# A change to a kernel

A Trainium2 kernel in Tile. Each change is traced through the code before it is run; then its result is given, and at the end why.

## The inputs

From the reference program:

~~~python
D_MODEL = 1024
BATCH = 1
SEQ = 256
DEPTH = 2
HEAD_DIM = 64
ROPE_DIM = HEAD_DIM // 4
ROPE_THETA = 500000.0
NORM_EPS = 1e-6
Q_BLOCK = 128
SCALE = HEAD_DIM ** -0.5
NEG = -1e30
FORCE = 1e9
NSA_HEADS = 5
CMP_BLOCK = 32
CMP_STRIDE = 16
CMP_HIDDEN = 128
SLC_BLOCK = 64
SLC_TOPN = 16
WIN = 512
DSA_HEADS = 5
IDX_HEADS = 8
IDX_DIM = 32
IDX_ROPE_DIM = IDX_DIM // 4
DSA_TOPK_MAX = 256
DIL_PAIRS = ((128, 1), (512, 4), (2048, 16))
DIL_HEADS_PER_GROUP = 2
DIL_HEADS = len(DIL_PAIRS) * DIL_HEADS_PER_GROUP
DIL_KEYS = DIL_PAIRS[0][0] // DIL_PAIRS[0][1] + 1
D_MIX = (NSA_HEADS + DSA_HEADS + DIL_HEADS) * HEAD_DIM
D_FF = 2816
CONV_WIDTH = 3
IN_SPLITS = (
    NSA_HEADS * HEAD_DIM,
    HEAD_DIM, HEAD_DIM,
    HEAD_DIM, HEAD_DIM,
    HEAD_DIM, HEAD_DIM,
    3 * NSA_HEADS,
    DSA_HEADS * HEAD_DIM, HEAD_DIM, HEAD_DIM,
    IDX_HEADS * IDX_DIM, IDX_DIM, IDX_HEADS,
    DIL_HEADS * HEAD_DIM, DIL_HEADS * HEAD_DIM, DIL_HEADS * HEAD_DIM,
)
def setup_inputs(seed: int = 0) -> dict:
    key = jax.random.key(seed)
    ks = jax.random.split(key, 13)
    nrm = lambda k, shape, scale: jax.random.normal(k, shape, jnp.float32) * scale
    return {
        'x': nrm(ks[0], (BATCH, SEQ, D_MODEL), 1.0),
        'norm1_g': 1.0 + nrm(ks[1], (DEPTH, D_MODEL), 0.01),
        'w_in': nrm(ks[2], (DEPTH, D_MODEL, D_IN), D_MODEL ** -0.5),
        'cmp_pos': nrm(ks[3], (DEPTH, 2, CMP_BLOCK, HEAD_DIM), 0.02),
        'cmp_w1': nrm(ks[4], (DEPTH, 2, CMP_BLOCK * HEAD_DIM, CMP_HIDDEN), (CMP_BLOCK * HEAD_DIM) ** -0.5),
        'cmp_w2': nrm(ks[5], (DEPTH, 2, CMP_HIDDEN, HEAD_DIM), CMP_HIDDEN ** -0.5),
        'w_out': nrm(ks[6], (DEPTH, D_MIX, D_MODEL), D_MIX ** -0.5),
        'norm2_g': 1.0 + nrm(ks[7], (DEPTH, D_MODEL), 0.01),
        'w_up': nrm(ks[8], (DEPTH, D_MODEL, 2 * D_FF), D_MODEL ** -0.5),
        'conv_w': nrm(ks[9], (DEPTH, CONV_WIDTH, D_FF), CONV_WIDTH ** -0.5),
        'conv_b': nrm(ks[10], (DEPTH, D_FF), 0.01),
        'w_down': nrm(ks[11], (DEPTH, D_FF, D_MODEL), D_FF ** -0.5),
        'final_g': 1.0 + nrm(ks[12], (D_MODEL,), 0.01),
    }
def setup_inputs(seed=0):
    import zlib
    import numpy as np
    out = dict(_drawn_inputs(seed))
    spreads = {}
    factors = {'norm1_g': 2.968, 'cmp_pos': 7.3, 'norm2_g': 3.979, 'conv_b': 5.569, 'final_g': 5.769}
    for name, (base, spread) in spreads.items():
        noise = np.random.default_rng([zlib.crc32(name.encode()), seed]).standard_normal(out[name].shape)
        drawn = base * np.exp(spread * noise) if base else spread * noise
        out[name] = __import__('jax').numpy.asarray(drawn.astype(out[name].dtype))
    for name, factor in factors.items():
        out[name] = (out[name] * factor).astype(out[name].dtype)
    return out
~~~

## The kernel

This version passes the check below. Parts that the changes do not touch are left out, as marked.

~~~python
import math
from contextlib import ExitStack, nullcontext
from functools import partial
from itertools import chain, zip_longest
import numpy as np
import concourse.bass as bass
import concourse.tile as tile
from concourse import mybir
from concourse._compat import with_exitstack
F32 = mybir.dt.float32
FR = mybir.dt.float32r
BF = mybir.dt.bfloat16
AF = mybir.ActivationFunctionType
OP = mybir.AluOpType
AX = mybir.AxisListType
L = 256
D = 1024
DEPTH = 2
DFF = 2816
NEG = -1e30
GONE = -3e38
LAG = 3
AHEAD = 5
NST, NHL = 5, 8
EPS = 1e-6
C_TAB, C_CB, C_M01, C_BLK, C_SEL, C_CAUS = 0, 96, 128, 160, 168, 184
CONSTS_W = C_CAUS + 128
B_CAUS, B_DIL = 0, 256
P_N2, P_CB, P_POS, P_CW = 0, 16, 60, 124
PARAMS_W = P_CW + 132
PIECES = ((0, 384), (384, 336), (1103, 360), (719, 384), (1463, 384), (1847, 384), (2231, 384))
W_IN = {c: sum(n for _, n in PIECES[:j]) for j, (c, n) in enumerate(PIECES)}
GROUPS = ((0, 1), (2, 3), (4,), (5, 6), (7,))
CONSTB_W = B_DIL + 6 * 128
def shape_constants():
    def rope(rot):
        inv = 1.0 / (500000.0 ** (np.arange(0, rot, 2, dtype=np.float32) / np.float32(rot)))
        ang = np.arange(L, dtype=np.float32)[:, None] * inv[None, :].astype(np.float32)
        c, s = np.cos(ang).astype(np.float32), np.sin(ang).astype(np.float32)
        return np.concatenate([c, c], 1), np.concatenate([s, -s], 1)
    ch, sh = rope(16)
    ci, si = rope(8)
    tab = np.concatenate([ch, sh, ci, si], 1).reshape(2, 128, 48).transpose(1, 0, 2)
    f = np.zeros((128, CONSTS_W), np.float32)
# ... lines 45 to 64 left out
def trunk(ctx, tc, x, xt, w_in, cmp_w1, cmp_w2, w_out, w_up, w_down, final_g, gains, params, eye, consts_f, consts_b, out):
    nc = tc.nc
    V, S, G, PE = nc.vector, nc.scalar, nc.gpsimd, nc.tensor
    keep = ctx.enter_context(tc.tile_pool(name="keep", bufs=1))
    wst = ctx.enter_context(tc.tile_pool(name="wst", bufs=1))
    act = ctx.enter_context(tc.tile_pool(name="act", bufs=1))
    def banks(es, *layout):
        pools = {r: es.enter_context(tc.tile_pool(name="ps_" + r, bufs=n, space=bass.MemoryType.PSUM,
                                                  reuse_waits="tile")) for r, n in layout}
        return lambda r: pools[r].tile([128, 512], F32, name="b" + r, tag=r)
    turn = [0]
    def evac(o, i):
        turn[0] += 1
        if turn[0] % 2:
            S.copy(o, i)
        else:
            V.tensor_copy(o, i)
    xr = keep.tile([128, 2, D], F32, name="xr")
    ident = keep.tile([128, 128], F32, name="ident")
    cola = keep.tile([128, 16], F32, name="cola")
    nc.scalar.dma_start(cola, gains)
    zero = keep.tile([128, 256], BF, name="zero")
    V.memset(zero, 0.0)
    warm = keep.tile([128, 2], F32, name="warm")
    V.memset(warm, 0.0)
    S.activation(warm, warm, AF.Exp)
    cf = keep.tile([128, CONSTS_W], F32, name="cf")
    cb = keep.tile([128, CONSTB_W], BF, name="cb")
    tab = cf[:, C_TAB:C_TAB + 96].rearrange("p (t c) -> p t c", t=2)
    cbias = cf[:, C_CB:C_CB + 32].rearrange("p (t n) -> p t n", t=2)
    cm01 = cf[:, C_M01:C_M01 + 32].rearrange("p (t n) -> p t n", t=2)
    blk = cf[:80, C_BLK:C_BLK + 5]
    sel = cf[:, C_SEL:C_SEL + 16]
    causf = cf[:, C_CAUS:C_CAUS + 128]
    causw = cb[:, B_CAUS:B_CAUS + 256]
    dilw = [cb[:, B_DIL + g * 256:B_DIL + (g + 1) * 256] for g in range(3)]
    neghalf = keep.tile([128, 2], F32, name="neghalf")
    V.memset(neghalf, -0.5)
    cols = keep.tile([128, PARAMS_W], F32, name="cols")
    gain1 = [cola[:, 8 * i:8 * i + 8] for i in range(DEPTH)]
    gain2 = [cols[:, P_N2 + 8 * i:P_N2 + 8 * i + 8] for i in range(DEPTH)]
    colp = cols[:, P_POS:P_POS + 64].rearrange("p (l c j) -> p l c j", l=DEPTH, c=2)
    def after(ins):
        return tc.issue_after(ins) if ins else nullcontext()
    def weight(src, a, n, then=None, behind=(None, None)):
        st = wst.tile([128, 1024], F32, name="st", tag="st", bufs=NST)
        hl = wst.tile([128, 2048], FR, name="hl", tag="hl", bufs=NHL)
        sv = st[:, :a * n].rearrange("p (a n) -> p a n", a=a)
        hv, lv = (hl[:, z:z + a * n].rearrange("p (a n) -> p a n", a=a) for z in (0, 1024))
        nc.sync.dma_start(st[:, :a * n], src)
        if then:
            then()
        with after(behind[0]):
            S.copy(hv, sv)
        with after(behind[1]):
            V.tensor_sub(lv, sv, hv.bitcast(F32))
        return hv, lv
    def piece(w, o, p, n):
        return w[o:o + p * n].rearrange("(p n) -> p n", n=n)
    def w_in_chunk(i, c0, n, then=(None,) * 4, behind=(None, None)):
        w = piece(w_in[i], W_IN[c0] * D, 4 * 128, 2 * n)
        return [weight(w[h * 128:(h + 1) * 128], 2, n, then[h], behind) for h in range(4)]
    def rms(ss, name):
        ms = keep.tile([128, 2], F32, name=name + "m", tag="ms", bufs=2)
        r = keep.tile([128, 2], F32, name=name, tag="rstd", bufs=2)
        G.tensor_add(ms, ss[:, :, 0], ss[:, :, 1])
        G.tensor_scalar(ms, ms, 1.0 / D, EPS, op0=OP.mult, op1=OP.add)
        G.tensor_tensor(r, ms, neghalf, op=OP.pow)
        return r
    def sumsq(ss, t, n):
        junk = keep.tile([128, 512], BF, name="junk", tag="junk", bufs=1)
        return S.activation(junk, xr[:, t, n * 512:(n + 1) * 512], AF.Square, accum_out=ss[:, t, n:n + 1])
    def new_ssq():
        return keep.tile([128, 2, 2], F32, name="ssq", tag="ssq", bufs=2)
    def transposed(bank, src, gain, hi, lo, k0, nk, role="t"):
        b = bank(role)
        for j in range(nk):
            for t in range(2):
                PE.transpose(b[:, j * 256 + t * 128:j * 256 + (t + 1) * 128],
                             src[:, t, (k0 + j) * 128:(k0 + j + 1) * 128], ident)
        h, l = (z[k0 // 4][:, k0 % 4:k0 % 4 + nk, :] for z in (hi, lo))
        for j in range(nk):
            g = gain[:, k0 + j:k0 + j + 1]
            bj = b[:, j * 256:(j + 1) * 256]
            l0 = S.activation(h[:, j, :], bj, AF.Copy, scale=g)
            l1 = V.scalar_tensor_tensor(l[:, j, :], bj, g, h[:, j, :].bitcast(F32), op0=OP.mult, op1=OP.subtract)
        return l0, l1
    def act_half():
        z = act.tile([128, 4, 2, L], FR, name="ahl", tag="ahl", bufs=3)
        return z[:, :, 0, :], z[:, :, 1, :], z
    def act_pair():
        return tuple(zip(act_half(), act_half()))
    def mm3(b, ahi, alo, whi, wlo, first, last):
        PE.matmul(b, ahi, whi, start=first, stop=False)
        PE.matmul(b, ahi, wlo, start=False, stop=False)
        return PE.matmul(b, alo, whi, start=False, stop=last)
    for i in range(DEPTH):
        with ExitStack() as es:
            if i == 0:
                bank = banks(es, ("t", 2), ("d", 2), ("s", 2), ("o", 2))
            else:
                bank = banks(es, ("d", 2), ("s", 2), ("t", 2), ("o", 2))
            pj = es.enter_context(tc.tile_pool(name="pj", bufs=1, reuse_waits="tile"))
            tmp = es.enter_context(tc.tile_pool(name="tmp", bufs=2, reuse_waits="tile"))
            w2 = pj.tile([128, 2, 64], F32, name="w2")
            first = second = None
            if i == 0:
                def idle(n):
                    b = bank("d")
                    for j in range(n):
                        PE.matmul(b[:, :256], zero[:, 0:128], zero, start=j == 0, stop=j == n - 1)
                idle(20)
                xq = [tmp.tile([128, 2, L], F32, name="xq", tag="P", bufs=5) for _ in range(4)]
                nc.sync.dma_start(xq[0].rearrange("p k t -> p (k t)"), xt[0])
                ssq = new_ssq()
                hhi, hlo, hhl = act_pair()
                first, second = [], []
                def later_loads(j):
                    if j < 3:
                        nc.sync.dma_start(xq[j + 1].rearrange("p k t -> p (k t)"), xt[j + 1])
                    elif j == 3:
                        nc.sync.dma_start(ident, eye)
                    elif j == 5:
                        for t in range(2):
                            nc.sync.dma_start(xr[:, t, :], x[0, t * 128:(t + 1) * 128, :])
                    elif j == 7:
                        nc.sync.dma_start(cf, consts_f)
                for j in range(8):
                    if j < 4:
                        for b in range(2):
                            k = 2 * j + b
                            g, h = gain1[0][:, k:k + 1], hhi[k // 4][:, k % 4, :]
                            S.activation(h, xq[j][:, b], AF.Copy, scale=g)
                            V.scalar_tensor_tensor(hlo[k // 4][:, k % 4, :], xq[j][:, b], g, h.bitcast(F32),
                                                   op0=OP.mult, op1=OP.subtract)
                    c, n = PIECES[j // 4]
                    w = piece(w_in[0], W_IN[c] * D, 4 * 128, 2 * n)[j % 4 * 128:(j % 4 + 1) * 128]
                    (first, second)[j // 4].append(weight(w, 2, n, partial(later_loads, j)))
            rstd = None
            rs8, rs16, rsh = (pj.tile([128, 2], F32, name=f"rs{j}") for j in range(3))
            def squares():
                for t in range(2):
                    sumsq(ssq, t, 0)
                    junk = pj.tile([128, 512], BF, name="junkv", tag="selb")
                    xs = xr[:, t, 512:D]
                    V.scalar_tensor_tensor(junk, xs, 1.0, xs, op0=OP.mult, op1=OP.mult, accum_out=ssq[:, t, 1:2])
            def scales():
                nonlocal rstd
                rstd = rms(ssq, "rstd")
                for r, f in ((rs8, -0.125), (rs16, 0.0625), (rsh, 0.5)):
                    last = G.tensor_scalar(r, rstd, f, None, op0=OP.mult)
                with after(last.ins):
                    if i == 0:
                        nc.gpsimd.dma_start(cols, params)
                    nc.gpsimd.dma_start(w2, cmp_w2[i].rearrange("h (c d) -> h c d", c=2))
                    if i == 0:
                        nc.gpsimd.dma_start(cb, consts_b)
            def project(c0, n, done, wh=None, role="d", lag=LAG):
                wh = wh or w_in_chunk(i, c0, n)
                bs = [bank(role), bank(role)]
                for half in range(4):
                    for t in range(2):
                        for k in range(2):
                            kk = half * 2 + k
                            q = slice(t * 128, (t + 1) * 128)
                            newest[0] = mm3(bs[t][:, :n], hhi[kk // 4][:, kk % 4, q], hlo[kk // 4][:, kk % 4, q],
                                wh[half][0][:, k, :], wh[half][1][:, k, :], kk == 0, kk == 7)
                        yield
                for t in range(2):
                    f = done(t, bs[t])
                    if f:
                        later.append([lag + t, f])
                yield
            dense, later, newest = [], [], [None]
            def fill(n=1000):
                while n and (dense or later):
                    n -= 1
                    for e in later:
                        e[0] -= 1
                    while later and later[0][0] <= 0:
                        later.pop(0)[1]()
                    while dense:
                        try:
                            next(dense[0])
                            break
                        except StopIteration:
                            dense.pop(0)
            def a_put(o, b, r, t):
                S.activation(o, b, AF.Copy, scale=r[:, t:t + 1])
            def v_put(o, b, r, t):
                V.tensor_scalar(o, b, r[:, t:t + 1], None, op0=OP.mult)
            def rope(src, dst, hw, t, e=None, twice=False):
                e = e or G
                o = 0 if hw == 8 else 32
                n = list(src.shape[:-1]) + [2 * hw]
                x1 = [slice(None)] * (len(n) - 1)
                cs, sn = tab[:, t, o:o + 2 * hw], tab[:, t, o + 2 * hw:o + 4 * hw]
                for _ in range(len(n) - 2):
                    cs, sn = cs[:, None], sn[:, None]
                p = tmp.tile(n, F32, name="rp", tag="rp")
                q = tmp.tile(n, F32, name="rq", tag="rq")
                at = lambda z, a, b: z[tuple(x1 + [slice(a, b)])]
                e.tensor_mul(p, at(src, 0, 2 * hw), cs.to_broadcast(n))
                e.tensor_mul(q, at(src, 0, 2 * hw), sn.to_broadcast(n))
                for a, b in ((0, hw), (hw, 0)):
                    u, v = at(p, a, a + hw), at(q, b, b + hw)
                    d = dst[..., a:a + hw]
                    if twice:
                        u, v = (z[:, :, None, :].to_broadcast(list(d.shape)) for z in (u, v))
                    e.tensor_add(d, u, v)
            def heads(ap, nh, d=64):
                return ap.rearrange("p (h d) -> p h d", h=nh, d=d)
            def turned(ins):
                b = bank("t")
                for j, src in enumerate(ins):
                    PE.transpose(b[:, j * 128:(j + 1) * 128], src, ident)
                return heads(b, 4, 128)[:, :len(ins), :]
            def scores(groups, qk):
                bs = [bank("s") for _ in groups]
                for j in range(max(map(len, groups))):
                    for b, segs in zip(bs, groups):
                        for t, h, o, nk in segs[j:j + 1]:
                            qa, ka = qk(t, h, nk)
                            PE.matmul(b[:, o:o + nk], qa, ka, start=True, stop=True)
                return bs
            def softmax_group(b, P, segs, mask, nm, den, col):
                for t, h, o, nk in segs:
                    c = slice(col(t, h), col(t, h) + 1)
                    V.tensor_tensor_reduce(P[:, o:o + nk], b[:, o:o + nk], mask(t, h), 1.0, 3e38, op0=OP.add,
                                           op1=OP.min, accum_out=nm[:, c])
                    S.activation(P[:, o:o + nk], P[:, o:o + nk], AF.Exp, bias=nm[:, c], scale=-1.0,
                                 accum_out=den[:, c])
            def split(o, src):
                S.copy(o[0], src)
                V.tensor_sub(o[1], src, o[0].bitcast(F32))
            def turn_P(P, n, tag="T"):
                b = bank("t")
                for j in range(n):
                    PE.transpose(b[:, j * 128:(j + 1) * 128], P[:, j * 128:(j + 1) * 128], ident)
                T = tmp.tile([128, 4, 128], F32, name="T", tag=tag, bufs={"T": 4, "P": 5}[tag])
                evac(T[:, :n, :], heads(b, 4, 128)[:, :n, :])
                return T
            def in_a_row(todo):
                last = None
                for product in chain(*zip_longest(*todo)):
                    if product:
                        with after(last):
                            last = product().ins
# ... lines 313 to 318 left out
                def product(t, hs, mv, j, nb):
                    c, p = hs[0] // 2, 64 - 64 * (hs[0] % 2)
                    return PE.matmul(acc[c // 2][p:p + 64, c % 2:c % 2 + len(hs), t, :], vv[:, 2, j, :], mv,
                                     start=t == 1 and j == 0, stop=t == 0)
# ... lines 323 to 328 left out
            def slot(t, h):
                return (h // 2, h % 2) if h < 4 or t else (2, 1)
            def pairs(src, t):
                o = 256 if t else 192
                return [src[:, 0:128], src[:, 128:256], src[:, o:o + 128]]
            def runs_of(segs):
                r = []
                for t, h, o, nk in segs:
                    if r and r[-1][0] == t and r[-1][1][0] // 4 == h // 4:
                        r[-1][1].append(h)
                    else:
                        r.append((t, [h], o, nk // 128))
                return r
            m0 = act_half()[:2]
            vv = pj.tile([128, 3, 2, 64], F32, name="vv")
            PI = pj.tile([128, 2, 360], F32, name="PI")
            def put_i(t, b):
                a_put(PI[:, t, 64:352], b[:, 64:352], rstd, t)
                a_put(vv[:, 2, t, :], b[:, 0:64], rstd, t)
                v_put(PI[:, t, 352:360], b[:, 352:360], rs16, t)
                rope(heads(PI[:, t, 64:352], 9, 32), heads(PI[:, t, 64:352], 9, 32), 4, t)
            ik = pj.tile([128, L], FR, name="ik")
            selb = pj.tile([128, 2, 256], BF, name="selb", tag="selb")
            def indexer_keys():
                kd = tmp.tile([128, 2, 4, 32], F32, name="kd", tag="Q", bufs=3)
                S.copy(kd, PI[:, :, None, 320:352].to_broadcast([128, 2, 4, 32]))
                b = bank("t")
                for t in range(2):
                    PE.transpose(b[:, t * 128:(t + 1) * 128], kd[:, t].rearrange("p a d -> p (a d)"), ident)
                S.copy(ik, b[:, :256])
                for p in (32, 96):
                    V.tensor_sub(ik[p:p + 32, :], b[p:p + 32, :256], ik[p:p + 32, :].bitcast(F32))
                yield
            def indexer(t):
                nk = 128 * (t + 1)
                per = 512 // nk
                acc = pj.tile([128, nk], F32, name=f"acc{t}")
# ... lines 366 to 368 left out
                for g in range(2):
                    qd = tmp.tile([128, 4, 4, 32], F32, name="qd", tag="Q", bufs=3)
# ... lines 371 to 375 left out
                    iq = tmp.tile([128, 512], FR, name="iq", tag="iq", bufs=1)
                    S.copy(iq, b)
                    V.tensor_sub(iq[64:128, :], b[64:128, :], iq[64:128, :].bitcast(F32))
                    for h0 in range(0, 4, per):
                        b = bank("s")
                        for j in range(per):
                            PE.matmul(b[:, j * nk:(j + 1) * nk], iq[:, (h0 + j) * 128:(h0 + j + 1) * 128], ik[:, :nk],
                                      start=True, stop=True)
                        r = tmp.tile([128, 512], F32, name="rel", tag="Q", bufs=3)
                        S.activation(r, b, AF.Relu)
                        for j in range(per):
                            h = 352 + 4 * g + h0 + j
                            V.scalar_tensor_tensor(acc, r[:, j * nk:(j + 1) * nk], PI[:, t, h:h + 1], acc,
                                                   op0=OP.mult, op1=OP.add)
                        yield
                for k in range(8):
                    m8 = tmp.tile([128, 8], F32, name="m8", tag="m8")
                    V.max(m8, acc)
                    V.match_replace(acc, m8, acc, GONE)
                    if k % 2:
                        yield
                V.tensor_scalar(selb[:, t, :nk], acc, GONE, -NEG, op0=OP.not_equal, op1=OP.mult)
                V.tensor_tensor(selb[:, t, nk - 128:nk], selb[:, t, nk - 128:nk], causw[:, 128:256], op=OP.max)
            qbT = pj.tile([128, 2, 4, 128], F32, name="qbT")
            kbT = qbT[:, :, 3, :]
            def put_b(t, b):
                PB = tmp.tile([128, 448], F32, name="PB", tag="PX")
                a_put(PB[:, 0:320], b[:, 0:320], rs8, t)
                v_put(heads(PB[:, 320:448], 2), b[:, None, 320:384].to_broadcast([128, 2, 64]), rstd, t)
                rope(heads(PB, 7), heads(PB, 7), 8, t)
                return lambda: evac(qbT[:, t], turned(pairs(PB, t) + [PB[:, 320:448]]))
            PA = pj.tile([128, 2, 512], F32, name="PA", tag="PA")
            qcT = pj.tile([128, 2, 3, 128], F32, name="qcT", tag="qcT")
            qrT = pj.tile([128, 2, 5, 128], FR, name="qrT", tag="qrT")
            def put_a0(t, b):
                QR = tmp.tile([128, 5, 2, 64], F32, name="QR", tag="PX")
                a_put(QR, heads(b[:, 0:320], 5)[:, :, None, :].to_broadcast([128, 5, 2, 64]), rs8, t)
                v_put(PA[:, t, 0:320], b[:, 0:320], rs8, t)
                v_put(PA[:, t, 320:512].rearrange("p (a d) -> p a d", d=64)[:, 0:3:2, :],
                      b[:, None, 320:384].to_broadcast([128, 2, 64]), rstd, t)
                rope(QR[:, :, 0], QR, 8, t, V, twice=True)
                def rest():
                    evac(qcT[:, t], turned(pairs(PA[:, t], t)))
                    for h, n in ((0, 3), (3, 2)):
                        b = turned([QR[:, h + j].rearrange("p a d -> p (a d)") for j in range(n)])
                        d = qrT[:, t, h:h + n, :]
                        S.copy(d, b)
                        V.tensor_sub(d[64:128], b[64:128], d[64:128].bitcast(F32))
                return rest
            PV = pj.tile([128, 2, 256], F32, name="PV")
            ksw = pj.tile([128, 2, 2, 2, 128], FR, name="ksw")
            gate = pj.tile([128, 2, 15], F32, name="gate")
            u2 = [pj.tile([128, 128], F32, name=f"u2{c}") for c in range(2)]
            def put_a1(t, b):
                v_put(PA[:, t, 384:448], b[:, 0:64], rstd, t)
                ab = b[:, 64:320].rearrange("p (a c d) -> p a c d", a=2, c=2)
                pv = PV[:, t].rearrange("p (a c d) -> p a c d", a=2, c=2)
                a_put(pv, ab[:, :, 0:1, :].to_broadcast([128, 2, 2, 64]), rstd, t)
                rope(pv, pv, 8, t, V)
                a_put(vv[:, 0:2, t, :], ab[:, :, 1, :], rstd, t)
                S.activation(gate[:, t], b[:, 320:335], AF.Tanh, scale=rsh[:, t:t + 1])
                def rest():
                    b = turned([PA[:, t, 320:448], PA[:, t, 384:512], PV[:, t, 0:128], PV[:, t, 128:256]])
                    for c in range(2):
                        for p in range(2):
                            q = slice(64 * p, 64 * p + 64)
                            V.tensor_copy(u2[c][q, t * 64:(t + 1) * 64], b[q, (c + p) % 2, p::2])
                    split([ksw[:, z, :, t, :] for z in range(2)], b[:, 2:4, :])
                return rest
            qT = pj.tile([128, 2, 3, 128], F32, name="qdT")
            kT = pj.tile([128, 3, 2, 128], F32, name="kdT")
            vd = pj.tile([128, 2, 384], F32, name="vd")
            def put_qk(r, dst):
                def put(t, b):
                    P_ = tmp.tile([128, 384], F32, name="PC", tag="PX")
                    a_put(P_, b[:, :384], r(), t)
                    rope(heads(P_, 6), heads(P_, 6), 8, t)
                    return lambda: evac(dst(t), turned([P_[:, a * 128:(a + 1) * 128] for a in range(3)]))
                return put
            dense += [project(0, 384, put_a0, first, lag=LAG + 3 * (i == 0)),
                      project(384, 336, put_a1, second, role="s", lag=LAG + 2 * (i == 0)),
                      project(1103, 360, put_i),
                      project(719, 384, put_b),
                      project(1463, 384, put_qk(lambda: rs8, lambda t: qT[:, t])),
                      project(1847, 384, put_qk(lambda: rstd, lambda t: kT[:, :, t, :])),
                      project(2231, 384, lambda t, b: a_put(vd[:, t, :], b[:, :384], rstd, t))]
            if i == 0:
                squares()
            scales()
            fill(18 + AHEAD + 2 * (i == 0))
            V.tensor_scalar(gate, gate, 0.5, 0.5, op0=OP.mult, op1=OP.add)
            gt = gate.rearrange("p t (h c) -> p t h c", c=3)
            oa = []
            def accumulator():
                return [bank("o").rearrange("p (c t q) -> p c t q", c=2, t=2) for _ in range(2)]
            def compressed():
                raw2 = []
                for c in range(2):
                    r = pj.tile([128, 17, 16], F32, name=f"raw{c}", tag=f"raw{c}")
                    G.memset(r[:, 0:16, 15], 0.0)
                    G.memset(r[:, 16], 0.0)
                    V.tensor_tensor(r[:, 0:16, 0:15],
                                    bass.AP(tensor=u2[c].tensor, offset=u2[c].offset,
                                            ap=[u2[c].ap[0], [1, 16], [8, 15]]),
                                    colp[:, i, c, :, None].to_broadcast([128, 16, 15]), op=OP.add)
                    raw2.append(r.rearrange("p j n -> p (j n)"))
                hs_ = []
                for c in range(2):
                    w1 = wst.tile([128, 16, 128], F32, name="w1", tag="hl", bufs=NHL)
                    nc.sync.dma_start(w1.rearrange("p j h -> p (j h)"), cmp_w1[i, c])
                    hb = bank("o")
# ... lines 487 to 490 left out
                    o = tmp.tile([128, 128], F32, name="hsum", tag="hsum")
# ... lines 492 to 494 left out
                for c in range(2):
                    PE.matmul(hb[:, c * 16:(c + 1) * 16], hs_[c], sel, start=True, stop=True)
                yield
                hx = pj.tile([128, 32], F32, name="hx")
                V.tensor_copy(hx, hb[:, :32])
                h3 = pj.tile([128, 32], F32, name="h3")
                V.tensor_mul(h3, hx, hx)
                V.tensor_scalar(h3, h3, 0.044715, 1.0, op0=OP.mult, op1=OP.add)
                V.tensor_mul(h3, h3, hx)
                S.activation(h3, h3, AF.Tanh, scale=math.sqrt(2.0 / math.pi))
                V.tensor_scalar(hx, hx, 0.5, None, op0=OP.mult)
                hid = pj.tile([128, 2, 16], F32, name="hid")
                V.scalar_tensor_tensor(hid.rearrange("p c n -> p (c n)"), h3, 1.0, hx, op0=OP.add, op1=OP.mult)
                vb = bank("o")
                w2k = pj.tile([128, 2, 64], F32, name="w2k")
                G.tensor_copy(w2k, w2[:, 0, None, :].to_broadcast([128, 2, 64]))
                PE.matmul(vb[:, 0:16], w2k.rearrange("p a d -> p (a d)"), hid[:, 0, :], start=True, stop=True)
                hr = pj.tile([128, 5, 16], F32, name="hr")
                V.tensor_copy(hr, hid[:, 1, None, :].to_broadcast([128, 5, 16]))
                PE.matmul(vb[:80, 64:128], hr.rearrange("p h n -> p (h n)"), w2[:, 1, :], start=True, stop=True)
                kbd = pj.tile([128, 2, 16], F32, name="kbd")
                V.memset(kbd, 0.0)
                V.tensor_copy(kbd[0:64, 0, :], vb[0:64, 0:16])
                V.tensor_copy(kbd[64:128, 1, :], vb[64:128, 0:16])
                vbd = pj.tile([80, 5, 64], F32, name="vbd")
                V.tensor_tensor(vbd, vb[:80, None, 64:128].to_broadcast([80, 5, 64]),
                                blk[:, :, None].to_broadcast([80, 5, 64]), op=OP.mult)
                yield
                sb = bank("s")
                for t in range(2):
                    for h2 in range(3):
                        o = t * 80 + h2 * 32
                        k2 = kbd.rearrange("p a n -> p (a n)") if h2 < 2 else kbd[:, slot(t, 4)[1], :]
                        PE.matmul(sb[:, o:o + k2.shape[1]], qcT[:, t, h2, :], k2, start=True, stop=True)
                sc = pj.tile([128, 2, 5, 16], F32, name="sc")
                V.tensor_tensor(sc, sb[:, :160].rearrange("p (t h n) -> p t h n", t=2, h=5),
                                cbias[:, :, None, :].to_broadcast([128, 2, 5, 16]), op=OP.add)
                cm = pj.tile([128, 2, 5], F32, name="cm")
                V.tensor_reduce(cm, sc, axis=AX.X, op=OP.min)
                V.tensor_tensor(sc, sc, cm[:, :, :, None].to_broadcast([128, 2, 5, 16]), op=OP.subtract)
                S.activation(sc, sc, AF.Exp, scale=-1.0)
                V.tensor_tensor(sc, sc, cm01[:, :, None, :].to_broadcast([128, 2, 5, 16]), op=OP.mult)
                cden = pj.tile([128, 2, 5], F32, name="cden")
                V.tensor_reduce(cden, sc, axis=AX.X, op=OP.add)
                V.tensor_scalar(cden, cden, 1e-30, None, op0=OP.max)
                cfac = pj.tile([128, 2, 5], F32, name="cfac")
                V.reciprocal(cfac, cden)
                V.tensor_mul(cfac, cfac, gt[:, :, :, 0])
                V.tensor_tensor(sc, sc, cfac[:, :, :, None].to_broadcast([128, 2, 5, 16]), op=OP.mult)
                yield
                pcT = pj.tile([80, 2, 128], F32, name="pcT")
# ... lines 546 to 550 left out
                for c in range(3):
                    w = vbd.rearrange("p h d -> p (h d)")[:, c * 128:min(c * 128 + 128, 320)]
                    PE.matmul(oa[0][c // 2][:w.shape[1], c % 2].rearrange("p t c -> p (t c)"), w,
                              pcT.rearrange("p t c -> p (t c)"), start=c != 1, stop=False)
                yield
            def caus_bias(t, h):
                return causw[:, 0 if t else 128:256]
            def indexed(acc):
                nm = pj.tile([128, 12], F32, name="nm")
                den, rec = (pj.tile([128, 4, 3], F32, name=z) for z in ("den", "rec"))
                def qk(t, h, nk):
                    j, p = slot(t, h)
                    return qbT[64 * p:64 * p + 64, t, j, :], kbT[64 * p:64 * p + 64, :nk // 128, :]
                def part(ps):
                    values_t([(segs, turn_P(P, sum(z[3] for z in segs) // 128)) for segs, P in ps], acc)
                ready = []
                for g, segs in enumerate(G5):
# ... lines 568 to 570 left out
                    P = tmp.tile([128, 512], F32, name="P", tag="P", bufs=5)
                    softmax_group(bs[g % 2], P, segs, lambda t, h: selb[:, t, :128 * (t + 1)], nm,
                                  den.rearrange("p g j -> p (g j)"), lambda t, h: at[t, h])
                    n = len(segs)
                    V.reciprocal(rec[:, g, :n], den[:, g, :n])
                    for j, (t, h, o, nk) in enumerate(segs):
                        V.tensor_scalar(P[:, o:o + nk], P[:, o:o + nk], rec[:, g, j:j + 1], None, op0=OP.mult)
                    yield
                    ready.append((segs, P))
# ... lines 580 to 584 left out
            def both():
                nm, den, rec = (pj.tile([128, 8, 4], F32, name=z) for z in ("nms", "dens", "recs"))
                GN = [[(1, 0)], [(1, 1)], [(1, 2)], [(1, 3)], [(1, 4)], [(0, 4)], [(0, 0), (0, 1)], [(0, 2), (0, 3)]]
                ready = []
                def values():
# ... lines 590 to 597 left out
                    def product(t, h, j, mv):
                        return PE.matmul(oa[0][h // 4][64 * (h % 2):64 * (h % 2) + 64, h // 2 % 2, t, :],
                                         vv[:, j // (t + 1), j % (t + 1), :], mv, start=False,
                                         stop=(t, h, j) in ((0, 0, 1), (0, 1, 1), (1, 4, 3)))
                    in_a_row([[partial(product, *r) for r in z] for z in todo[::-1]])
                    yield
                for g, segs in enumerate(GN):
                    b = bank("s")
                    P = tmp.tile([128, 512], F32, name="P", tag="P", bufs=5)
                    for x, (t, h) in enumerate(segs):
                        for z in range(2):
                            if t:
                                o, k = b, ksw[:, z].rearrange("p a t c -> p (a t c)")
                            else:
                                o, k = heads(b[:, x * 256:x * 256 + 256], 2, 128), ksw[:, z, :, 0, :]
                            PE.matmul(o, qrT[:, t, h, :], k, start=z == 0, stop=z == 1)
                    n = 0
                    for x, (t, h) in enumerate(segs):
                        for a in range(2):
                            nk = 128 * (t + 1)
                            o = slice(x * 256 + a * nk, x * 256 + (a + 1) * nk)
                            V.tensor_tensor_reduce(P[:, o], b[:, o], caus_bias(t, h), 1.0, 3e38, op0=OP.add,
                                                   op1=OP.min, accum_out=nm[:, g, n:n + 1])
                            S.activation(P[:, o], P[:, o], AF.Exp, bias=nm[:, g, n:n + 1], scale=-1.0,
                                         accum_out=den[:, g, n:n + 1])
                            n += 1
                    V.reciprocal(rec[:, g, :n], den[:, g, :n])
                    t, h = segs[0]
                    V.tensor_mul(rec[:, g, :n].rearrange("p (h c) -> p h c", c=2),
                                 rec[:, g, :n].rearrange("p (h c) -> p h c", c=2), gt[:, t, h:h + n // 2, 1:3])
                    for k in range(n):
                        o = slice(k * 128 * (t + 1), (k + 1) * 128 * (t + 1))
                        V.tensor_scalar(P[:, o], P[:, o], rec[:, g, k:k + 1], None, op0=OP.mult)
                    ready.append((segs, P))
                    yield
                    if g % 4 == 3:
                        yield from values()
            xs_ = chain(compressed(), both())
            ys_ = chain(indexer_keys(), indexer(1), indexer(0))
            for n, _ in enumerate(xs_):
                fill(2)
                if n:
                    next(ys_, None)
            for _ in ys_:
                fill(1)
            split([z[:, 0:2, :] for z in m0], oa[0][0].rearrange("p c t q -> p c (t q)"))
            split([z[0:64, 2, :] for z in m0], oa[0][1][0:64, 0].rearrange("p t q -> p (t q)"))
            ob = accumulator()
            for _ in indexed(ob):
                fill(1)
            fill()
            m1 = act_half()[:2]
            ob = [o.rearrange("p c t q -> p c (t q)") for o in ob]
            split([z[64:128, 2:4, :] for z in m0], ob[0][64:128])
# ... lines 652 to 656 left out
            def out_part(*groups):
                ks = sum(groups, ())
                for n in range(2):
                    bs, ws = [bank("d"), bank("d")], {}
                    def products(t, g):
                        q = slice(t * 128, (t + 1) * 128)
                        for k in g:
                            mm3(bs[t], mhi[k // 4][:, k % 4, q], mlo[k // 4][:, k % 4, q], ws[g][0][:, k - g[0]],
                                ws[g][1][:, k - g[0]], k == ks[0], k == ks[-1])
                    for g in groups:
                        ws[g] = weight(piece(w_out[i], (8 * n + g[0]) * 128 * 512, 128, len(g) * 512), len(g), 512)
                        if g in groups[:-2]:
                            for t in range(2):
                                products(t, g)
                            yield
                    for t in range(2):
                        for g in groups[-2:]:
                            products(t, g)
                        xs = xr[:, t, n * 512:(n + 1) * 512]
                        V.tensor_tensor(xs, bs[t], xs, op=OP.add)
                        yield
            dense.append(out_part(*GROUPS[:3]))
            nm = pj.tile([128, 12], F32, name="nmd")
            den = pj.tile([128, 12], F32, name="dend")
            ob = accumulator()
            Pd = [pj.tile([128, 2, 384], F32, name=f"Pd{g}", tag=z) for g, z in enumerate(("PA", "qcT", "qrT"))]
            def qk(t, h, nk):
                p = 64 * (h % 2)
                return qT[p:p + 64, t, h // 2, :], kT[p:p + 64, h // 2, :nk // 128, :]
            def dil_bias(t, h):
                return dilw[h // 2][:, 0 if t else 128:256]
            for g in range(3):
                two = [[(0, h, 0, 128), (1, h, 128, 256)] for h in (2 * g, 2 * g + 1)]
# ... lines 690 to 692 left out
            mm_ = pj.tile([128, 2, 2], F32, name="mmd")
            V.tensor_reduce(mm_, nm4, axis=AX.X, op=OP.min)
            fac = pj.tile([128, 2, 3, 2], F32, name="facd")
# ... lines 696 to 698 left out
            zz = pj.tile([128, 2, 3, 2], F32, name="zz")
            V.tensor_mul(zz, fac, den.rearrange("p (t g h) -> p t g h", t=2, g=3))
            zs = pj.tile([128, 2, 2], F32, name="zs")
            V.tensor_reduce(zs, zz.rearrange("p t g h -> p t h g"), axis=AX.X, op=OP.add)
            V.reciprocal(zs, zs)
            V.tensor_tensor(fac, fac, zs[:, :, None, :].to_broadcast([128, 2, 3, 2]), op=OP.mult)
            fill(1)
            Ts = []
            for g in range(3):
                for p in range(2):
                    for t, z in ((0, slice(0, 128)), (1, slice(128, 384))):
                        x, r = Pd[g][:, p, z], fac[:, t, g, p:p + 1]
                        if t:
                            S.activation(x, x, AF.Copy, scale=r)
                        else:
                            V.tensor_scalar(x, x, r, None, op0=OP.mult)
                Ts.append([turn_P(Pd[g][:, p], 3, "TP"[(2 * g + p) // 4]) for p in range(2)])
            def product(g, p, j):
                h = 2 * g + p
                return PE.matmul(ob[g // 2][64 * p:64 * p + 64, g % 2, j:2, :], vd[:, j, h * 64:(h + 1) * 64],
                                 Ts[g][p][:, 2 * j:2 + j, :], start=j == 0, stop=j == 1)
# ... lines 720 to 722 left out
            split([z[:, 3, :] for z in m1], ob[1][:, 0])
            fill()
            dense.append(out_part(*GROUPS[3:]))
            fill(2)
            hhi, hlo, hhl = act_pair()
            def half2(n):
                for k0 in (0, 2):
                    last = transposed(bank, xr, gain2[i], hhi, hlo, 4 * n + k0, 2)
                for t in range(2):
                    sumsq(ssq, t, n)
                return [z.ins for z in last]
            ready = half2(0)
            fill()
            half2(1)
            rstd = rms(ssq, "rstd2")
            R = keep.tile([128, 2, L], F32, name="R", tag="R", bufs=1)
            b = bank("t")
            for t in range(2):
                PE.matmul(b[:, t * 128:(t + 1) * 128], rstd[:, t:t + 1].to_broadcast([128, 128]), ident,
                          start=True, stop=True)
            S.copy(R[:, 0, :], b[:, :256])
            G.tensor_copy(R[:, 1, :], R[:, 0, :])
            R = R.rearrange("p a c -> p (a c)")
        with ExitStack() as es:
            order = ("n0", "n1", "u0", "u1") if i == 0 else ("n0", "u0", "n1", "u1")
            bank = banks(es, *((r, 2) for r in order))
            mp = es.enter_context(tc.tile_pool(name="mp", bufs=2, reuse_waits="tile"))
            dn = {}
            NF = DFF // 256
            hs = {}
            def up(f):
                wh = {}
                for au, h in ((0, 0), (1, 0), (0, 1), (1, 1)) if f == 0 else ((0, 0), (0, 1), (1, 0), (1, 1)):
                    wh[au, h] = weight(w_up[i, f, au, h], 4, 256, behind=ready if (f, h) == (0, 1) else (None, None))
                wd = [weight(w_down[i, (2 * f + s) * 128:(2 * f + s + 1) * 128, :], 1, 1024) for s in range(2)]
                order = [(au, s, range(8)) for au in range(2) for s in range(2)]
                if f == 0:
                    order = [(au, s, ks) for ks in (range(4), range(4, 8)) for s in range(2) for au in range(2)]
                bs, sums = {}, [mp.tile([128, 2, L], F32, name=n, tag=n) for n in ("sa", "su")]
                for au, s, ks in order:
# ... lines 763 to 770 left out
                    if ks[-1] == 7:
                        cross = mp.tile([128, L], F32, name="cross", tag="cross", bufs=4)
                        S.copy(cross, o[:, L:])
                        V.tensor_tensor(sums[au][:, s], o[:, :L], cross, op=OP.add)
                        if s == 1 and au == 0:
                            a = mp.tile([128, 512], F32, name="a", tag="a")
                            V.tensor_mul(a, sums[0].rearrange("p s t -> p (s t)"), R)
                c = mp.tile([128, 512], F32, name="c", tag="c")
# ... lines 779 to 786 left out
                th = mp.tile([128, 512], F32, name="th", tag="th")
# ... lines 788 to 790 left out
                u = mp.tile([128, 2, L], F32, name="u", tag="u")
                h_hi = mp.tile([128, 2, L], FR, name="h_hi", tag="h_hi")
                h_lo = mp.tile([128, 2, L], FR, name="h_lo", tag="h_lo")
# ... lines 794 to 801 left out
            def down(fs, which, part=slice(0, 512), into=None):
                for n, t in which:
                    f1 = NF - 3 if i == DEPTH - 1 and (n, t) == (1, 1) and into is None else NF - 1
                    for f in fs:
                        h_hi, h_lo, wd = hs[f]
                        for s in range(2):
                            wh, wl = wd[s]
                            q, c = slice(t * 128, (t + 1) * 128), slice(n * 512 + part.start, n * 512 + part.stop)
                            mm3(dn[n, t] if into is None else into, h_hi[:, s, q], h_lo[:, s, q], wh[:, 0, c], wl[:, 0, c],
                                f == (0 if into is None else fs[0]) and s == 0, f == f1 and s == 1)
            def add(n, t, part=slice(0, 512), b=None):
                xs = xr[:, t, n * 512 + part.start:n * 512 + part.stop]
                V.tensor_tensor(xs, dn[n, t] if b is None else b, xs, op=OP.add)
                return xs
# ... lines 816 to 839 left out
            fg = wst.tile([128, D], F32, name="fg", tag="st", bufs=NST)
            nc.gpsimd.dma_start(fg, bass.AP(tensor=final_g.tensor, offset=final_g.offset, ap=[[0, 128], [1, D]]))
            add(1, 1)
            for t in range(2):
                m = [keep.tile([128, 1], F32, name=f"fin{j}{t}") for j in range(3)]
                sq = keep.tile([128, 3], F32, name=f"fins{t}")
                r = keep.tile([128, 1], F32, name=f"finr{t}")
                y = mp.tile([128, D], F32, name="y", tag="y", bufs=2)
                pieces = [(0, 0, 512), (1, 0, 512)] if t == 0 else [(0, 0, 512), (1, 0, 256), (1, 256, 512)]
                for j, (n, a, b) in enumerate(pieces):
# ... lines 850 to 854 left out
                    junk = keep.tile([128, 512], BF, name="junk", tag="junk", bufs=1)
# ... lines 856 to 888 left out
def kernel(**inputs):
# ... lines 890 to 896 left out
    for name, a in given:
        arrays[f"in_{name}_dram"] = a
        args.append(nc.dram_tensor(f"in_{name}_dram", a.shape, mybir.dt.from_np(a.dtype), kind="ExternalInput").ap())
    args.append(nc.dram_tensor("out_0_dram", (1, L, D), F32, kind="ExternalOutput").ap())
# ... lines 901 to 905 left out
~~~

## The check

Each version is built for the chip and then run in the instruction-level simulator with its race detector on. The run must end, and the outputs must be finite and agree with the reference within bounds. A version can fail by a data race, a semaphore race, a deadlock, NaN or inf, wrong values, a read of memory that it has not written, or a refusal by the build. The simulator fills memory that was never written with NaN and refuses most reads of bytes that still belong to an earlier tile. Tile gives a tile its slot at its first write; tiles of one tag take their slots in the order in which the code first writes them, while other ready work may be reordered; a deadlock over slots is found when the kernel is built.

## Change 1, to the kernel above

~~~diff
--- before.py
+++ after.py
@@ -106,7 +106,7 @@
     colp = cols[:, P_POS:P_POS + 64].rearrange("p (l c j) -> p l c j", l=DEPTH, c=2)
     def after(ins):
         return tc.issue_after(ins) if ins else nullcontext()
-    def weight(src, a, n, then=None, behind=(None, None)):
+    def weight(src, a, n, then=None, behind=(None, None), summed=False):
         st = wst.tile([128, 1024], F32, name="st", tag="st", bufs=NST)
         hl = wst.tile([128, 2048], FR, name="hl", tag="hl", bufs=NHL)
         sv = st[:, :a * n].rearrange("p (a n) -> p a n", a=a)
@@ -116,6 +116,10 @@
             then()
         with after(behind[0]):
             S.copy(hv, sv)
+        if summed:
+            S.activation(lv, sv, AF.Copy, scale=-1.0)
+            nc.gpsimd.dma_start(hl[:, 1024:1024 + a * n].bitcast(F32), st[:, :a * n], accum_op=OP.add)
+            return hv, lv
         with after(behind[1]):
             V.tensor_sub(lv, sv, hv.bitcast(F32))
         return hv, lv
@@ -123,7 +127,7 @@
         return w[o:o + p * n].rearrange("(p n) -> p n", n=n)
     def w_in_chunk(i, c0, n, then=(None,) * 4, behind=(None, None)):
         w = piece(w_in[i], W_IN[c0] * D, 4 * 128, 2 * n)
-        return [weight(w[h * 128:(h + 1) * 128], 2, n, then[h], behind) for h in range(4)]
+        return [weight(w[h * 128:(h + 1) * 128], 2, n, then[h], behind, c0 > 1103 or c0 == 719) for h in range(4)]
     def rms(ss, name):
         ms = keep.tile([128, 2], F32, name=name + "m", tag="ms", bufs=2)
         r = keep.tile([128, 2], F32, name=name, tag="rstd", bufs=2)
@@ -413,7 +417,7 @@
                 v_put(PA[:, t, 0:320], b[:, 0:320], rs8, t)
                 v_put(PA[:, t, 320:512].rearrange("p (a d) -> p a d", d=64)[:, 0:3:2, :],
                       b[:, None, 320:384].to_broadcast([128, 2, 64]), rstd, t)
-                rope(QR[:, :, 0], QR, 8, t, V, twice=True)
+                rope(QR[:, :, 0], QR, 8, t, V if i else G, twice=True)
                 def rest():
                     evac(qcT[:, t], turned(pairs(PA[:, t], t)))
                     for h, n in ((0, 3), (3, 2)):
@@ -431,7 +435,7 @@
                 ab = b[:, 64:320].rearrange("p (a c d) -> p a c d", a=2, c=2)
                 pv = PV[:, t].rearrange("p (a c d) -> p a c d", a=2, c=2)
                 a_put(pv, ab[:, :, 0:1, :].to_broadcast([128, 2, 2, 64]), rstd, t)
-                rope(pv, pv, 8, t, V)
+                rope(pv, pv, 8, t, V if i else G)
                 a_put(vv[:, 0:2, t, :], ab[:, :, 1, :], rstd, t)
                 S.activation(gate[:, t], b[:, 320:335], AF.Tanh, scale=rsh[:, t:t + 1])
                 def rest():
@@ -462,7 +466,7 @@
             if i == 0:
                 squares()
             scales()
-            fill(18 + AHEAD + 2 * (i == 0))
+            fill(18 + AHEAD)
             V.tensor_scalar(gate, gate, 0.5, 0.5, op0=OP.mult, op1=OP.add)
             gt = gate.rearrange("p t (h c) -> p t h c", c=3)
             oa = []
@@ -627,7 +631,10 @@
                                  rec[:, g, :n].rearrange("p (h c) -> p h c", c=2), gt[:, t, h:h + n // 2, 1:3])
                     for k in range(n):
                         o = slice(k * 128 * (t + 1), (k + 1) * 128 * (t + 1))
-                        V.tensor_scalar(P[:, o], P[:, o], rec[:, g, k:k + 1], None, op0=OP.mult)
+                        if k % 2:
+                            S.activation(P[:, o], P[:, o], AF.Copy, scale=rec[:, g, k:k + 1])
+                        else:
+                            V.tensor_scalar(P[:, o], P[:, o], rec[:, g, k:k + 1], None, op0=OP.mult)
                     ready.append((segs, P))
                     yield
                     if g % 4 == 3:
~~~

### Trace

1. The diff, hunk by hunk.
- `weight` gains `summed=False`.
- With `summed`, the lo half of the `hl` tile (tag `hl`, 8 slots) is written by `S.activation(lv, sv, AF.Copy, scale=-1.0)`. It is then added to by a Pool-queue DMA from `st` (tag `st`, 5 slots).
- `w_in_chunk` passes `c0 > 1103 or c0 == 719`.
- `put_a0`'s rope (tiles `rp`, `rq`, `QR`) moves from V to G for i = 0.
- `put_a1`'s rope (`PV`) moves from V to G for i = 0.
- `fill(18 + AHEAD + 2 * (i == 0))` becomes `fill(18 + AHEAD)`. It touches no tile itself, only how many generator steps and deferred calls run before the next code.
- In `both`, odd k scale `P` on S in place of V.

2. `summed`, arithmetic. `S.copy(hv, sv)` rounds sv into a float32r tile. The second activation writes a float32r view too, so it produces the rounded value with the sign flipped, -hv. The DMA adds the fp32 source, giving sv - hv, which is what `V.tensor_sub(lv, sv, hv.bitcast(F32))` gave. Shapes: a = 2 and n = 384, so `hl[:, 1024:1792]` against `st[:, :768]`, both [128, 768] fp32. The c0 values selected are 719, 1463, 1847 and 2231, all of width 384; 1103 keeps the old path.

3. `summed`, legality. The Trainium skill's DMA page ties accumulate during DMA to SWDGE, and this DMA is on `nc.gpsimd`. Source and destination are both F32 after the bitcast, so there is no cast. The destination names each element once. That page also warns that an accumulating DMA must be ordered against other accesses of the same bytes. The writer before it is the activation on `lv`, the readers after it are the `mm3` matmuls on `whi, wlo`. All go through the same tile, so Tile's tracking puts semaphores on both sides. The final bytes are deposited through an F32 view and read as float32r; whether the builder objects to a producer that is not rounding is not stated by the Trainium skill, so this stays a small open risk.

4. `summed`, slots. `st` is now also held until the DMA has read it. A chunk takes four `st` and four `hl` tiles. The DMA waits on its own load and activation, and the activation only on an `hl` slot released by earlier matmuls. No printed dependency runs from those earlier matmuls to this later DMA. No cycle is found.

5. Ropes on G. `tab` is in SBUF (`cf`). In `put_a0` the source is `QR`, in `put_a1` it is `pv`, a view of `PV`; `rp` and `rq` are SBUF. No operand is in PSUM, so GpSimd may take them. Both ropes read `cf`, loaded by `later_loads(7)`, traced earlier. In place on `pv`: p and q are computed from `pv` before `tensor_add(d, u, v)` writes it, tile dependencies intact. This closes.

6. The fill count, run by hand for i = 0. A `project` yields 4 halves x 2 t = 8 times; its ninth `next` calls `done` for t = 0, 1, appends `[lag + t, f]` to `later`, and yields. The tenth `next` raises StopIteration, and within the same fill step `while dense` goes to the next generator. So each project costs 9 steps.
- Steps 1 to 9: `put_a0`. Lag is `LAG + 3 * (i == 0)` = 6, so after step 9 `later` has 6 and 7.
- Each step first decrements every entry. The two `put_a0` rests fire at steps 15 and 16.
- Steps 10 to 18: `put_a1`. Lag is `LAG + 2 * (i == 0)` = 5, so after step 18 `later` has 5 (t = 0) and 6 (t = 1).
- Steps 19, 20, 21, 22, 23 decrement: 4/5, 3/4, 2/3, 1/2, 0/1. At step 23 the t = 0 rest fires; the t = 1 entry stands at 1.

7. Old limit for i = 0: 18 + 5 + 2 = 25, so step 24 fired the t = 1 rest. New limit: 23. The loop `while n and (dense or later)` stops after step 23 with `put_a1`'s `rest` for t = 1 still in `later`. For i = 1 the lag is 3, entries 3 and 4 fire at steps 21 and 22, inside 23, so layer 1 is unaffected.

8. Does anything run that rest before its outputs are read? After `fill` come the `gate` scaling and `oa`. `gate` is written in `put_a1` itself, not in `rest`, so it is complete for both t. Then `for n, _ in enumerate(xs_)` advances `xs_` before the body's `fill(2)`. The first advance runs `compressed()` up to its first `yield`.

9. That segment contains the `V.tensor_tensor(r[:, 0:16, 0:15], bass.AP(tensor=u2[c].tensor, ..., ap=[u2[c].ap[0], [1, 16], [8, 15]]), ...)`. Element indices run from 0 to 15 + 8 x 14 = 127, all 128 columns of `u2[c]`. The writer is `V.tensor_copy(u2[c][q, t * 64:(t + 1) * 64], b[q, (c + p) % 2, p::2])` inside `rest`. With t = 0 it writes columns 0 to 63; columns 64 to 127 come only from the t = 1 call. That call is traced in the later `fill(2)`, so in program order the read precedes the write. Tile's dependencies follow traced order: it sees a write-after-read there and holds the copy back until after the read.

10. Could `u2` hold something harmless? `u2` is allocated in `pj` just above `put_a1`, with no memset printed; the code between its allocation and the first `compressed` advance is fully printed and has no other writer. In layer 0 the `pj` pool is freshly opened, so the bytes of columns 64 to 127 were never written by this tile. The left-out lines 487 to 494 in `compressed` come after the read and cannot help.

11. Other rest outputs. `ksw[:, :, :, 1]` is written by the same delayed rest, but `both` starts only after `compressed`'s yields, with several `fill(2)` calls in between, so it is written first. `qcT` and `qrT` come from the `put_a0` rests, fired at 15 and 16.

12. The `both` hunk. `S.activation(..., AF.Copy, scale=rec[:, g, k:k + 1])` uses a [128, 1] SBUF scale and fp32 SBUF data in place, after the reciprocal and gate product on V, ordered through `rec`. For segments with n = 2, k = 1 covers columns 256 to 511 when t = 1; for n = 4, k = 1 and 3 cover 128-wide pieces. The V and S slices are disjoint. This closes.

13. Weighing. The `u2` read in layer 0 occurs on every schedule, because trace order fixes it before the write. It is met before any later effect of the new weight path on outputs. The NaN fill would otherwise carry into `raw`, the compression matmuls and onward, but the first event is the read of never-written columns 64 to 127. The float32r producer question is a lesser, unsettled risk of a build refusal. The forecast is a failure by a read of unwritten memory.

Verdict before the run: it reads memory that it has not written, or goes out of bounds (chance of passing: 3 in 100).

### Result

The version read memory that it had not written, or went out of bounds.

~~~text
RuntimeError: Attempt to read data for sbuf tensor u20_204 (id: 54) accessed memory that's partially uninitialized
~~~

## Trying a fix

Step 9 of the trace found this fault. The name `u20_204` is likely `u2[0]`, the tile `u20`: in layer 0 its columns 64 to 127 are still unwritten when `compressed` reads all 128, which fits "partially uninitialized". The shortened `fill(18 + AHEAD)` set it off; the t = 1 `rest` must fall due by step 23.

~~~diff
--- before.py
+++ after.py
@@ -458,5 +458,5 @@
                 return put
             dense += [project(0, 384, put_a0, first, lag=LAG + 3 * (i == 0)),
-                      project(384, 336, put_a1, second, role="s", lag=LAG + 2 * (i == 0)),
+                      project(384, 336, put_a1, second, role="s", lag=LAG + (i == 0)),
                       project(1103, 360, put_i),
                       project(719, 384, put_b),
~~~

With lag 4 the entries after step 18 are 4 and 5, so the two `put_a1` rests run at steps 22 and 23, the last inside `fill(18 + AHEAD)`. Both halves of `u2` are then written before `compressed` reads them. Each rest takes one "t" bank, of which two exist, and the later order is that of layer 1, so a new slot deadlock is unlikely. The accumulating DMA into float32r tiles remains the main risk, now run further. Chance of passing: 80 in 100.

The patched version passed the check.

The patch moves only the two `put_a1` rests in layer 0, and with it the refused read of `u20_204`, by its name `u2[0]`, is gone. The pass thus agrees with the count that puts both rests before the `compressed` read. The patched version was not run on a chip. The patch cures the fault and keeps every hunk of the change. It gives up one fill step between `put_a1` and each of its rests in layer 0. One more step in `fill(18 + AHEAD)` for layer 0 would be another place to mend. No run tested a hunk alone.

## Why change 1 failed

The deciding rule is Tile's, applied to the order that the code gives: Tile orders accesses as they are traced, so a read traced first is never made to wait for a later write. Before the change, `2 * (i == 0)` made the layer 0 fill 25 steps long and so protected the read. On a chip (not run) half of `u2[0]` and `u2[1]` would hold leftover bytes and spoil the layer 0 compression: real harm, beyond the checker's objection.

The trace in hindsight. The forecast was right. Steps 6 to 9 decided it, and their counts hold.

Step 4 is false where it says "No printed dependency runs from those earlier matmuls to this later DMA". One does run: an earlier matmul releases the `hl` slot, `S.copy(hv, sv)` and the activation take it, and the DMA follows. A cycle would need the opposite direction as well. The same step is also too narrow where it has the activation wait "only on an `hl` slot": the activation reads `sv`, so it waits for the load of `st` too.

The open float32r doubt of steps 3 and 13 is settled for the build and the simulator, since the patched version keeps the `summed` path and passes. The trace named no second definite fault, and none showed.

To carry over. When a change shortens a counted fill that also runs deferred writers, or lengthens their lag, count the step at which every deferred call falls due, the last t included, and compare it with the first traced read of what that call writes.
